# A change to a kernel

A Trainium2 kernel in raw Bass for eight cores. Each change is traced through the code before it is run; then its result is given, and at the end why.

## The inputs

From the reference program:

~~~python
D_MODEL = 1024
BATCH = 8
SEQ = 4096
DEPTH = 1
DEC_BATCH = 8
DEC_SEQ = 64
PAST_LEN = 1024
CHUNK = 64
Q_BLOCK = 128
CONV_WIDTH = 3
D_CONV = D_MODEL
N_HEADS = 16
QK_NOPE = 64
QK_ROPE = 32
V_HEAD = 64
Q_LORA = 512
KV_LORA = 256
ROPE_THETA = 10000.0
N_MEM = 256
MEM_HEADS = 4
MEM_HEAD_DIM = D_MODEL // MEM_HEADS
D_FF = 4 * D_MODEL
EPS = 1e-6
IN_COLS = 3 * D_CONV + Q_LORA + KV_LORA + QK_ROPE + 2 * D_MODEL
ATTN_SCALE = (QK_NOPE + QK_ROPE) ** -0.5
MEM_SCALE = MEM_HEAD_DIM ** -0.5
kernel_name = 'hybrid_shortconv_mla_stream_step'
def setup_inputs(seed: int = 0) -> dict:
    key = jax.random.key(seed)
    ks = jax.random.split(key, 32)
    def nrm(k, shape, scale):
        return jax.random.normal(k, shape, jnp.float32) * scale
    def gain(k, shape):
        return 1.0 + 0.01 * jax.random.normal(k, shape, jnp.float32)
    return {
        'x_prompt': nrm(ks[0], (BATCH, SEQ, D_MODEL), 1.0),
        'x_sample': nrm(ks[1], (DEC_BATCH, DEC_SEQ, D_MODEL), 1.0),
        'cache_conv': nrm(ks[2], (DEPTH, DEC_BATCH, CONV_WIDTH - 1, D_CONV), 1.0),
        'cache_ckv': nrm(ks[3], (DEPTH, DEC_BATCH, PAST_LEN, KV_LORA), 1.0),
        'cache_krope': nrm(ks[4], (DEPTH, DEC_BATCH, PAST_LEN, QK_ROPE), 1.0),
        'cache_mem_k': nrm(ks[5], (DEPTH, DEC_BATCH, N_MEM, MEM_HEADS, MEM_HEAD_DIM), 1.0),
        'cache_mem_v': nrm(ks[6], (DEPTH, DEC_BATCH, N_MEM, MEM_HEADS, MEM_HEAD_DIM), 1.0),
        'mem_prompt': nrm(ks[7], (BATCH, N_MEM, D_MODEL), 1.0),
        'g_mix': gain(ks[8], (DEPTH, D_MODEL)),
        'w_in': nrm(ks[9], (DEPTH, D_MODEL, IN_COLS), D_MODEL ** -0.5),
        'w_conv': nrm(ks[10], (DEPTH, CONV_WIDTH, D_CONV), CONV_WIDTH ** -0.5),
        'w_conv_out': nrm(ks[11], (DEPTH, D_CONV, D_MODEL), D_CONV ** -0.5),
        'g_q': gain(ks[12], (DEPTH, Q_LORA)),
        'w_uq': nrm(ks[13], (DEPTH, Q_LORA, N_HEADS * (QK_NOPE + QK_ROPE)), Q_LORA ** -0.5),
        'g_kv': gain(ks[14], (DEPTH, KV_LORA)),
        'w_ukv': nrm(ks[15], (DEPTH, KV_LORA, N_HEADS * (QK_NOPE + V_HEAD)), KV_LORA ** -0.5),
        'w_mla_out': nrm(ks[16], (DEPTH, N_HEADS * V_HEAD, D_MODEL), (N_HEADS * V_HEAD) ** -0.5),
        'w_mix_out': nrm(ks[17], (DEPTH, D_MODEL, D_MODEL), D_MODEL ** -0.5),
        'g_mem_q': gain(ks[18], (DEPTH, D_MODEL)),
        'g_mem_kv': gain(ks[19], (DEPTH, D_MODEL)),
        'w_qm': nrm(ks[20], (DEPTH, D_MODEL, MEM_HEADS * MEM_HEAD_DIM), D_MODEL ** -0.5),
        'w_km': nrm(ks[21], (DEPTH, D_MODEL, MEM_HEADS * MEM_HEAD_DIM), D_MODEL ** -0.5),
        'w_vm': nrm(ks[22], (DEPTH, D_MODEL, MEM_HEADS * MEM_HEAD_DIM), D_MODEL ** -0.5),
        'w_om': nrm(ks[23], (DEPTH, MEM_HEADS * MEM_HEAD_DIM, D_MODEL), D_MODEL ** -0.5),
        'g_mlp': gain(ks[24], (DEPTH, D_MODEL)),
        'w_up': nrm(ks[25], (DEPTH, D_MODEL, D_FF), D_MODEL ** -0.5),
        'w_down': nrm(ks[26], (DEPTH, D_FF, D_MODEL), D_FF ** -0.5),
        'g_final': gain(ks[27], (D_MODEL,)),
    }
~~~

## The kernel

This version passes the check below. Parts that the changes do not touch are left out, as marked.

~~~python
import numpy as np
from contextlib import ExitStack
import concourse.bass as bass
import concourse.mybir as mybir
from concourse.bass_utils import run_bass_kernel_spmd
F32 = mybir.dt.float32
BF16 = mybir.dt.bfloat16
ALU = mybir.AluOpType
AF = mybir.ActivationFunctionType
ENGS = ['pe', 'act', 'dve', 'pool', 'sp']
D = 1024
T = 4096
TS = 64
PAST = 1024
NH = 16
DFF = 4096
NMEM = 256
EPS = 1e-6
ATTN_SCALE = 96.0 ** -0.5
# ... lines 20 to 24 left out
class _Op:
    __slots__ = ('eng', 'fn', 'deps', 'is_dma', 'signal', 'sem', 'val', 'dma_j', 'carry', 'odd')
class Prog:
# ... lines 28 to 46 left out
        op.odd = odd
# ... lines 48 to 89 left out
    def run(self, wait_carry_on=None, final=False):
# ... lines 91 to 96 left out
        for e in ENGS:
            for op in self.ops[e]:
# ... lines 99 to 102 left out
                elif op.is_dma:
# ... lines 104 to 107 left out
                    self.dma_hist[e].append((op.sem, op.val))
# ... lines 109 to 117 left out
        for e in ENGS:
            for op in self.ops[e]:
                if op.is_dma:
                    if op.carry:
                        new_carry.append((op.sem, op.val))
# ... lines 123 to 136 left out
        with nc.Block() as block:
            hooks = {'pe': block.tensor, 'act': block.scalar, 'dve': block.vector,
                     'pool': block.gpsimd, 'sp': block.sync}
            def make(e):
                def body(eng):
# ... lines 142 to 151 left out
                    for op in self.ops[e]:
                        if op.is_dma and not op.odd and op.dma_j >= ring:
# ... lines 154 to 171 left out
class RR:
    def __init__(self, items):
        self.items = items
        self.i = 0
    def get(self):
        it = self.items[self.i % len(self.items)]
        self.i += 1
        return it
class Banks(RR):
    def __init__(self, items):
        RR.__init__(self, items)
        self.held = set()
    def get(self):
        for _ in range(len(self.items)):
            it = RR.get(self)
            if it[1] not in self.held:
                return it
        raise RuntimeError('no bank')
    def hold(self):
        it = self.get()
        self.held.add(it[1])
        return it
    def free(self, cell):
        self.held.discard(cell)
def build_program():
    nc = bass.Bass("TRN2", target_bir_lowering=False)
    def din(name, shape):
        return nc.dram_tensor(name, list(shape), F32, kind="ExternalInput").ap()
    def dout(name, shape):
        return nc.dram_tensor(name, list(shape), F32, kind="ExternalOutput").ap()
    def dint(name, shape):
        return nc.dram_tensor(name, list(shape), BF16, kind="Internal").ap()
    x_p = din("x_p", [T, D]); x_s = din("x_s", [TS, D])
    cckv = din("cckv", [PAST, 256]); ckr = din("ckr", [PAST, 32])
    cmk = din("cmk", [NMEM, D]); cmv = din("cmv", [NMEM, D]); memp = din("memp", [NMEM, D])
    w_in = din("w_in", [D, IN_COLS])
    w_conv_out = din("w_conv_out", [D, D]); g_q = din("g_q", [512]); w_uqn = din("w_uqn", [512, 1024])
# ... lines 209 to 214 stand in the diff
    identf = din("identf", [128, 128])
    maskc = din("maskc", [4, 3072])
    gcols_h = din("gcols_h", [128, 32])
    wconv_h = din("wconv_h", [128, 24])
    cconv_h = din("cconv_h", [128, 16])
    rt_tm = din("rt_tm", [T + TS, 64]); rt_c = din("rt_c", [128, T + TS]); rt_s = din("rt_s", [128, T + TS])
    y_p = dout("y_p", [T, D]); y_s = dout("y_s", [TS, D])
    nconv_p = dout("nconv_p", [128, 16]); nckv_p = dout("nckv_p", [T, 256]); nkr_p = dout("nkr_p", [T, 32])
    nmk_p = dout("nmk_p", [NMEM, D]); nmv_p = dout("nmv_p", [NMEM, D])
    nconv_s = dout("nconv_s", [128, 16]); nckv_s = dout("nckv_s", [TS, 256]); nkr_s = dout("nkr_s", [TS, 32])
# ... lines 225 to 269 left out
    qscr = dint("qscr", [4, 128, T])
    qsn_s = dint("qsn_s", [8, 128, TS])
    qsr_s = dint("qsr_s", [4, 128, TS])
    knsc = dint("knsc", [8, 128, T])
    vsc = dint("vsc", [8, 128, NH * 260])
    with ExitStack() as gs:
        P = Prog(nc, gs, dma_ring=DMA_RING)
        def dma(q, out, in_, reads, writes, carry=False, odd=False):
            P.emit(q, lambda e: e.dma_start(out=out, in_=in_), reads, writes, dma=True, carry=carry, odd=odd)
        def mm(out, lhsT, rhs, start, stop, reads, writes):
            P.emit('pe', lambda e: e.matmul(out, lhsT=lhsT, rhs=rhs, start=start, stop=stop), reads, writes)
        def mms(out, lhsT, rhs, start, stop, reads, writes):
            P.emit('pe', lambda e: e.matmul(out, lhsT=lhsT, rhs=rhs, start=start, stop=stop, skip_group_check=True),
                   reads, writes)
        def tr(out, in_, ident, reads, writes):
            P.emit('pe', lambda e: e.transpose(out, in_, ident), reads, writes)
        def act(out, in_, func, reads, writes, scale=1.0, bias=0.0, accum=None):
            if accum is None:
                P.emit('act', lambda e: e.activation(out=out, in_=in_, func=func, bias=bias, scale=scale), reads, writes)
            else:
                P.emit('act', lambda e: e.activation(out=out, in_=in_, func=func, bias=bias, scale=scale,
                                                     accum_out=accum), reads, writes)
        def tt(eng, out, in0, in1, op, reads, writes):
            P.emit(eng, lambda e: e.tensor_tensor(out=out, in0=in0, in1=in1, op=op), reads, writes)
        def ts(eng, out, in0, s1, op0, reads, writes):
            P.emit(eng, lambda e: e.tensor_scalar(out=out, in0=in0, scalar1=s1, scalar2=None, op0=op0), reads, writes)
# ... lines 296 to 298 left out
        def cp(eng, out, in_, reads, writes):
            if eng == 'act':
                P.emit('act', lambda e: e.copy(out=out, in_=in_), reads, writes)
            else:
                P.emit(eng, lambda e: e.tensor_copy(out=out, in_=in_), reads, writes)
        def mset(eng, ap, val, writes):
            P.emit(eng, lambda e: e.memset(ap, val), (), writes)
        def recip(out, in_, reads, writes):
            P.emit('dve', lambda e: e.reciprocal(out=out, in_=in_), reads, writes)
        def rstd_ops(m_ap, lnt_ap, rstd_ap, cell):
            act(lnt_ap, m_ap, AF.Ln, [cell], [cell], bias=EPS)
            act(rstd_ap, lnt_ap, AF.Exp, [cell], [cell], scale=-0.5)
        def gsb(name, shape, dt):
            return gs.enter_context(nc.sbuf_tensor(name, list(shape), dt))
        ident = gsb("ident", [128, 128], BF16)
        gcols = gsb("gcols", [128, 4, 8], F32)
        Kb = [gsb("Kb%d" % i, [100, T], BF16) for i in range(2)]
        memKTp = gsb("memKTp", [128, 8, NMEM], BF16)
        memVp = gsb("memVp", [128, 2, D], BF16)
# ... lines 318 to 322 left out
        oTs = gsb("oTs", [128, 8, TS], BF16)
        nTs = gsb("nTs", [128, 8, TS], BF16)
        with ExitStack() as sA:
            def sa(name, shape, dt):
                return sA.enter_context(nc.sbuf_tensor(name, list(shape), dt))
            w_insub = G1[:, 0:6400].rearrange("p (k c) -> p k c", k=8)
            w_uqn_sb = sa("w_uqn_sb", [128, 4, 1024], BF16)
            w_uqr_sb = sa("w_uqr_sb", [128, 4, 512], BF16)
            w_uqs_sb = sa("w_uqs_sb", [128, 4, 512], BF16)
            w_uk_sb = sa("w_uk_sb", [128, 2, 1024], BF16)
            w_uv_sb = sa("w_uv_sb", [128, 2, 1024], BF16)
            gq_b = G1[:, 6400:7424].bitcast(F32)
            gkv_b = G1[:, 7424:7936].bitcast(F32)
            ckvT_s = G3[:, :].rearrange("p (k c) -> p k c", k=2)
            XT = sa("xt", [128, 4, D], F32)
            XN = [sa("xn%d" % i, [128, D], BF16) for i in range(2)]
            junk = sa("junkA", [128, D], BF16)
            nTb = [sa("nT%d" % i, [128, 8, 512], BF16) for i in range(2)]
            CQN = [sa("cqn%d" % i, [128, 512], BF16) for i in range(2)]
            CQNT = [G2[:, 4160:6208].rearrange("p (k c) -> p k c", k=4), sa("cqnT1", [128, 4, 512], BF16)]
            CKVT = [G2[:, 6208:7232].rearrange("p (k c) -> p k c", k=2), sa("ckvT1", [128, 2, 512], BF16)]
            CKVO = [sa("ckvo%d" % i, [128, 4, 256], F32) for i in range(2)]
            CKVB = [G2[:, 7232 + 256 * i:7488 + 256 * i] for i in range(2)]
            KRO = [sa("kro%d" % i, [128, 4, 32], F32) for i in range(2)]
            KRP = [sa("krp%d" % i, [128, 96], BF16) for i in range(2)]
            RTM = [sa("rtm%d" % i, [128, 4, 64], F32) for i in range(2)]
            RFC = [sa("rfc%d" % i, [128, 512], F32) for i in range(2)]
# ... lines 350 to 356 stand in the diff
            T2 = sa("t2_", [128, 512], F32)
# ... lines 358 to 370 stand in the diff
            Q0 = G3[:, 0:2048].rearrange("p (h x) -> p h x", h=4)
            WMx = sa("wmx", [128, 8, 512], BF16)
            WM = [WMx, nTb[1]]
            psf = [sA.enter_context(nc.psum_tensor("psfA%d" % i, [128, 512], F32)) for i in range(6)]
            psb = [sA.enter_context(nc.psum_tensor("psbA%d" % i, [128, 1024], BF16)) for i in range(2)]
            PF = RR([(psf[i], 'psf%d' % i) for i in range(6)])
            PB = RR([(psb[i], 'psb%d' % i) for i in range(2)])
            tiles = [dict(x=x_s, TT=TS, rt0=T)]
            for k in range(8):
                tiles.append(dict(x=x_p[k * 512:(k + 1) * 512, :], TT=512, rt0=k * 512))
# ... lines 381 to 385 left out
            def load_x_to(n):
                while xload[0] < min(n, 33):
                    k = xload[0]
                    src = x_s if k == 0 else x_p[(k - 1) * 128:k * 128, :]
                    dma('sp', XT[0:src.shape[0], k % 4, :], src, [], [('xt', k % 4)])
# ... lines 391 to 404 left out
            dma('pool', ident[:], identf, [], ['ident'])
            dma('sp', gcols[:], gcols_h.rearrange("p (g c) -> p g c", g=4), [], ['gcols'], odd=True)
            for hf in range(2):
                dma('pool', w_insub[:, 4 * hf:4 * hf + 4, :],
                    w_in[512 * hf:512 * hf + 512, 3072:3872].rearrange("(kc p) c -> p kc c", p=128), [],
                    [('w_insub', hf)])
            dma('sp', gq_b[:], g_q.partition_broadcast(128), [], ['gq_b'], odd=True)
            dma('sp', gkv_b[:], g_kv.partition_broadcast(128), [], ['gkv_b'], odd=True)
            load_tabs(0)
            load_rf(0)
            load_tabs(1)
            load_rf(1)
            dma('pool', w_uqn_sb[:], w_uqn.rearrange("(kc p) c -> p kc c", p=128), [], ['w_uq'])
            dma('pool', w_uqr_sb[:], w_uqr.rearrange("(kc p) c -> p kc c", p=128), [], ['w_uqr'])
            dma('pool', w_uqs_sb[:], w_uqs.rearrange("(kc p) c -> p kc c", p=128), [], ['w_uqs'])
# ... lines 420 to 432 stand in the diff
                return 'act' if evi[0] % 2 == 0 else 'dve'
            def nrm_a1(it, s):
                TT, nsub, np_, b = geo(it)
                st = STAT[b]; stc = ('stat', b, s)
                k = xsub(it, s)
                xt = XT[0:np_, k % 4, :]; xtc = ('xt', k % 4)
                act(junk[0:np_, :], xt, AF.Square, [xtc], ['junkA', stc],
                    scale=1.0 / 32.0, accum=st[0:np_, s:s + 1])
                rstd_ops(st[0:np_, s:s + 1], st[0:np_, 12 + s:13 + s], st[0:np_, 24 + s:25 + s], stc)
            def nrm_a2(it, s):
# ... lines 443 to 445 left out
                xt = XT[0:np_, k % 4, :]; xtc = ('xt', k % 4)
                ts('dve', XN[s % 2][0:np_, :], xt, st[0:np_, 24 + s:25 + s], ALU.mult,
                   [xtc, stc], [('xn', s % 2)])
                load_x_to(k + 5)
            def nrm_b(it, s):
                TT, nsub, np_, b = geo(it)
                xn = XN[s % 2]; xnc = ('xn', s % 2)
                pt_, pc = PB.get()
                for c in range(8):
                    tr(pt_[:, c * 128:c * 128 + np_], xn[0:np_, c * 128:(c + 1) * 128], ident[0:np_, 0:np_],
                       [xnc, 'ident'], [pc])
                dst = nTs[:, :, 0:np_] if it == 0 else nTb[b][:, :, s * 128:s * 128 + np_]
                tt('dve', dst, pt_[:, :].rearrange("p (c t) -> p c t", c=8)[:, :, 0:np_],
                   gcols[:, 0, :].unsqueeze(2).broadcast_to([128, 8, np_]), ALU.mult,
# ... lines 460 to 464 left out
            def part_a(it, s):
                TT, nsub, np_, b = geo(it)
                nT = nTs if it == 0 else nTb[b]
                psA, cA = PF.get()
                psB, cB = PF.get()
                abank[(it, s)] = (psA, cA, psB, cB)
                for kc in range(8):
                    mm(psA[0:np_, 0:512], nT[:, kc, s * 128:s * 128 + np_], w_insub[:, kc, 0:512],
                       kc == 0, kc == 7, [('nT', b, s), ('w_insub', kc // 4)], [cA])
                for kc in range(8):
                    mm(psB[0:np_, 0:288], nT[:, kc, s * 128:s * 128 + np_], w_insub[:, kc, 512:800],
                       kc == 0, kc == 7, [('nT', b, s), ('w_insub', kc // 4)], [cB])
            def part_a1(it, s):
# ... lines 478 to 480 left out
                act(junk[0:np_, 0:512], psA[0:np_, 0:512], AF.Square, [cA], ['junkA', sc],
                    scale=512.0 ** -0.5, accum=sst[0:np_, 0:1])
                act(junk[0:np_, 0:256], psB[0:np_, 0:256], AF.Square, [cB], ['junkA', sc],
                    scale=1.0 / 16.0, accum=sst[0:np_, 1:2])
                rstd_ops(sst[0:np_, 0:2], sst[0:np_, 2:4], sst[0:np_, 4:6], sc)
            def part_a2(it, s):
# ... lines 487 to 490 left out
                stt('dve', cqn[0:np_, :], psA[0:np_, 0:512], sst[0:np_, 4:5], gq_b[0:np_, :],
                    ALU.mult, ALU.mult, [cA, sc, 'gq_b'], [cqc])
                ckvo = CKVO[b]; co = ('ckvo', b, s)
                stt('dve', ckvo[0:np_, s, :], psB[0:np_, 0:256], sst[0:np_, 5:6], gkv_b[0:np_, :],
                    ALU.mult, ALU.mult, [cB, sc, 'gkv_b'], [co])
                ta = TA[s % 2]; tac = ('ta', s % 2)
                tt('dve', ta[0:np_, 0:32], psB[0:np_, 256:288], RTM[b][0:np_, s, 0:32], ALU.mult,
                   [cB, ('rtm', b)], [tac])
                tt('dve', ta[0:np_, 32:64], psB[0:np_, 256:288], RTM[b][0:np_, s, 32:64], ALU.mult,
# ... lines 500 to 502 left out
                tt('pool', kro[0:np_, s, 16:32], ta[0:np_, 16:32], ta[0:np_, 32:48], ALU.add, [tac], [ko])
                ckvb = CKVB[s % 2]; ckc = ('ckvb', s % 2)
                cp('pool', ckvb[0:np_, :], ckvo[0:np_, s, :], [co], [ckc])
                krp = KRP[s % 2]; krc = ('krp', s % 2)
                cp('pool', krp[0:np_, 64:96], kro[0:np_, s, :], [ko], [krc])
            def part_b(it, s):
                TT, nsub, np_, b = geo(it)
                cqn = CQN[s % 2]; cqc = ('cqn', s % 2)
                pt_, pc = PB.get()
                for c in range(4):
                    tr(pt_[:, c * 128:c * 128 + np_], cqn[0:np_, c * 128:(c + 1) * 128], ident[0:np_, 0:np_],
                       [cqc, 'ident'], [pc])
                ckvb = CKVB[s % 2]; ckc = ('ckvb', s % 2)
                for c in range(2):
                    tr(pt_[:, 512 + c * 128:512 + c * 128 + np_], ckvb[0:np_, c * 128:(c + 1) * 128],
                       ident[0:np_, 0:np_], [ckc, 'ident'], [pc])
                krp = KRP[s % 2]; krc = ('krp', s % 2)
                tr(pt_[0:96, 768:768 + np_], krp[0:np_, :], ident[0:np_, 0:np_], [krc, 'ident'], [pc])
                cp('act', CQNT[b][:, :, s * 128:s * 128 + np_],
# ... lines 522 to 535 stand in the diff
                    dma('sp', out_ckv.rearrange("(s p) c -> p s c", p=np_), CKVO[b][0:np_, 0:nsub, :],
                        [('ckvo', b, q) for q in range(nsub)], [])
                    dma('sp', out_kr.rearrange("(s p) c -> p s c", p=np_), KRO[b][0:np_, 0:nsub, :],
# ... lines 539 to 552 stand in the diff
                    late.pop(0)()
                if fn is not None:
                    late.append(fn)
            def q_nope(it, pr):
                TT, nsub, np_, b = geo(it)
                ps1, c1 = PF.get()
                cells = [('cqnT', b, s) for s in range(nsub)]
                for kc in range(4):
                    mm(ps1[:, 0:TT], w_uqn_sb[:, kc, pr * 128:(pr + 1) * 128], CQNT[b][:, kc, 0:TT],
                       kc == 0, kc == 3, cells + ['w_uq'], [c1])
                qn, qnc, qnw = stage()
                cp('act', qn[:, 0:TT], ps1[:, 0:TT], [c1], qnw)
                dst = qsn_s[pr] if it == 0 else qscn[pr][:, (it - 1) * 512:it * 512]
                store(lambda: dma('act', dst, qn[:, 0:TT], [qnc], [('qscn', it, pr)]))
            def q_rope(it, qd):
                TT, nsub, np_, b = geo(it)
                ps1, c1 = PF.get()
                ps2, c2 = PF.get()
                cells = [('cqnT', b, s) for s in range(nsub)]
                for (ps, pc, w, wc) in ((ps1, c1, w_uqr_sb, 'w_uqr'), (ps2, c2, w_uqs_sb, 'w_uqs')):
                    for kc in range(4):
                        mm(ps[:, 0:TT], w[:, kc, qd * 128:(qd + 1) * 128], CQNT[b][:, kc, 0:TT],
                           kc == 0, kc == 3, cells + [wc], [pc])
                t1 = T1[qd % 2]; t2 = T2
                tt('dve', t1[:, 0:TT], ps1[:, 0:TT], RFC[b][:, 0:TT], ALU.mult, [c1, ('rfc', b)], [('t1', qd % 2)])
                tt('dve', t2[:, 0:TT], ps2[:, 0:TT], RFS[b][:, 0:TT], ALU.mult, [c2, ('rfs', b)], ['t2'])
                qr, qrc, qrw = stage()
                tt('pool', qr[:, 0:TT], t1[:, 0:TT], t2[:, 0:TT], ALU.add, [('t1', qd % 2), 't2'], qrw)
                dst = qsr_s[qd] if it == 0 else qscr[qd][:, (it - 1) * 512:it * 512]
                dma('sp', dst, qr[:, 0:TT], [qrc], [('qscr', it)])
            def k_pair(it, pr):
                b = it % 2
                ps1, c1 = PF.get()
                cells = [('ckvT', b, s) for s in range(4)]
                for kc in range(2):
                    mm(ps1[:, :], w_uk_sb[:, kc, pr * 128:(pr + 1) * 128], CKVT[b][:, kc, :], kc == 0, kc == 1,
                       cells + ['w_uk'], [c1])
                kn, kc_, knw = stage()
                cp('act', kn[:, :], ps1[:, :], [c1], knw)
                store(lambda: dma('act', knsc[pr][:, (it - 1) * 512:it * 512], kn[:, :], [kc_], [('knsc', it, pr)]))
            def v_sub(it, s):
                b = it % 2
                for hf in range(2):
                    ps1, c1 = PF.get()
                    for kc in range(2):
                        mm(ps1[:, :], CKVT[b][:, kc, s * 128:(s + 1) * 128], w_uv_sb[:, kc, hf * 512:(hf + 1) * 512],
                           kc == 0, kc == 1, [('ckvT', b, s), 'w_uv'], [c1])
                    cp(('dve', 'act')[hf], VT[b][:, hf * 8:hf * 8 + 8, s, 0:64],
                       ps1[:, :].rearrange("p (h d) -> p h d", d=64), [c1], [('vt', b, s, hf)])
                if s == 3:
                    dma('sp', vsc[it - 1], VT[b].rearrange("p h s c -> p (h s c)"),
                        [('vt', b, q, hf) for q in range(4) for hf in range(2)] + [('vt1', b)], [('vsc', it)])
            def fill(it, k, mid=None):
                q_nope(it, 2 * k)
                q_nope(it, 2 * k + 1)
                if it > 0:
                    k_pair(it, 2 * k)
                if mid is not None:
                    mid()
                q_rope(it, k)
                if it > 0:
                    k_pair(it, 2 * k + 1)
# ... lines 615 to 678 stand in the diff
                    tr(pt_[:, c * 64:(c + 1) * 64], Os[:, c * 128:(c + 1) * 128], ident[0:64, 0:64],
                       [('Os', 2 * c), ('Os', 2 * c + 1), 'ident'], [pc])
                cp('dve', oTs[:, :, :], pt_[:, 0:512].rearrange("p (c t) -> p c t", c=8), [pc], ['oTs'])
            memx = XT
            mnT = nTb[0]
            def mem_sample():
                mb = WMx[:, 0:4, :].rearrange("p (s a) b -> p s (a b)", s=2)
                dma('pool', mb, cmk.rearrange("(s p) d -> p s d", p=128), [], ['wmx'])
                dma('pool', memVs[:], cmv.rearrange("(s p) d -> p s d", p=128), [], ['memVs'])
            def mem_sample_t():
                mb = WMx[:, 0:4, :].rearrange("p (s a) b -> p s (a b)", s=2)
                for s in range(2):
                    pt_, pc = PB.get()
                    for c in range(8):
                        tr(pt_[:, c * 128:(c + 1) * 128], mb[:, s, c * 128:(c + 1) * 128], ident[:, :],
                           ['wmx', 'ident'], [pc])
                    cp('dve', memKTs[:, :, s * 128:(s + 1) * 128],
                       pt_[:, :].rearrange("p (c t) -> p c t", c=8), [pc], ['memKTs'])
            wmi = [0]
            wmq = []
            wmc = [['wmx'], [('nT', 1, q) for q in range(4)]]
            def load_wm(src, hf):
                k = wmi[0] % 2
                wmi[0] += 1
                dma('pool', WM[k][:], src[:, hf * 512:hf * 512 + 512].rearrange("(kc p) c -> p kc c", p=128), [],
                    wmc[k])
                wmq.append((WM[k], wmc[k]))
            def mem_prompt_x():
                for s in range(2):
                    dma('sp', memx[:, s, :], memp[s * 128:(s + 1) * 128, :], [], [('xt', s)])
            def mem_prompt_a():
                st = STAT[0]
                for s in range(2):
                    stc = ('stat', 0, s)
                    act(junk[:, :], memx[:, s, :], AF.Square, [('xt', s)], ['junkA', stc],
                        scale=1.0 / 32.0, accum=st[:, s:s + 1])
                    rstd_ops(st[:, s:s + 1], st[:, 12 + s:13 + s], st[:, 24 + s:25 + s], stc)
                    ts('dve', XN[s % 2][:, :], memx[:, s, :], st[:, 24 + s:25 + s], ALU.mult,
                       [('xt', s), stc], [('xn', s % 2)])
            def mem_prompt_t():
                for s in range(2):
                    pt_, pc = PB.get()
                    for c in range(8):
                        tr(pt_[:, c * 128:(c + 1) * 128], XN[s % 2][:, c * 128:(c + 1) * 128], ident[:, :],
                           [('xn', s % 2), 'ident'], [pc])
                    tt('dve', mnT[:, :, s * 128:(s + 1) * 128], pt_[:, :].rearrange("p (c t) -> p c t", c=8),
                       gcols[:, 3, :].unsqueeze(2).broadcast_to([128, 8, 128]), ALU.mult, [pc, 'gcols'],
                       [('nT', 0, s)])
            def mem_half(is_k, hf):
                base = 2 if is_k else 0
                wp, wc = wmq.pop(0)
                for s in range(2):
                    ps, pc = PF.get()
                    for kc in range(8):
                        mm(ps[:, :], mnT[:, kc, s * 128:(s + 1) * 128], wp[:, kc, :], kc == 0, kc == 7,
                           [('nT', 0, s)] + wc, [pc])
                    cp('act', XT[:, base + s, hf * 512:(hf + 1) * 512], ps[:, :], [pc], [('xt', base + s)])
            def mem_out(is_k):
                base = 2 if is_k else 0
                out = nmk_p if is_k else nmv_p
                if is_k:
# ... lines 740 to 746 stand in the diff
                for s in range(2):
                    pt_, pc = PB.get()
                    for c in range(8):
# ... lines 750 to 756 stand in the diff
                dma('sp', K0[64:96, :, :], Kb[0][64:96, 0:512].unsqueeze(1).broadcast_to([32, NH, 512]),
                    [('Kbr', 0)], ['K0r'])
                dma('sp', K0[96:100, :, :], maskb[:, 2560:3072].unsqueeze(1).broadcast_to([4, NH, 512]), ['maskb'], ['K0m'])
                dma('sp', Q0[0:64, :, :],
                    qscn[0:2].rearrange("c (two r) t -> r (c two) t", two=2)[:, :, 0:512],
                    [('qscn', 1, pr) for pr in range(2)], [('ckvT_s', t) for t in range(9)])
                dma('sp', Q0[64:96, :, :], qscr[0].rearrange("(f r) t -> r f t", f=4)[:, :, 0:512], [('qscr', 1)], ['Q0r'])
                dma('sp', Q0[96:100, :, :], maskb[:, 0:2048].rearrange("j (h q) -> j h q", h=4), ['maskb'], ['Q0m'])
                dma('sp', V0.rearrange("p h k c -> p (h k c)"), vsc[0], [('vsc', 1)],
                    [('vt', 1, q, hf) for q in range(4) for hf in range(2)] + [('vt1', 1)])
# ... lines 767 to 776 left out
            part_a2(0, 0)
            nrm_b(*sub_of(0))
            nrm_a2(*sub_of(1))
            nrm_a1(*sub_of(2))
            part_b(0, 0)
            nrm_b(*sub_of(1))
            nrm_a2(*sub_of(2))
# ... lines 784 to 800 stand in the diff
                it, s = sub_of(g)
                if s == 0 and it + 1 < NT:
                    load_tabs(it + 1)
                if g + 4 < NG:
                    nrm_a1(*sub_of(g + 4))
                part_a(it, s)
# ... lines 807 to 823 left out
                        queue += [(lambda m=None, i_=it - 1, k_=k: fill(i_, k_, m)) for k in range(4)]
                if s == 1 and it >= 2:
                    load_rf(it)
                if g >= 5 and side:
                    side.pop(0)()
                if g == 8:
# ... lines 830 to 846 stand in the diff
                    load_wm(w_km, 1)
            mem_prompt_a()
            while queue:
                queue.pop(0)(lambda: None)
            part_b(NT - 1, 3)
            mem_prompt_t()
# ... lines 853 to 855 left out
            while side:
                side.pop(0)()
# ... lines 858 to 870 left out
        with ExitStack() as sC:
# ... lines 872 to 885 left out
            for nm in ('hT', 'wT', 'mT'):
                act_set_s[nm] = sc_(nm + "_s", [128, 8, TS], BF16)
            HID = [G2[:, 4096 * i:4096 * i + 4096].rearrange("p (c x) -> p c x", c=8) for i in range(2)]
            HIDs = [sc_("hids%d" % i, [128, 8, TS], BF16) for i in range(2)]
# ... lines 890 to 908 left out
            RR_ = RR([(RC[i], ('RC', i)) for i in range(2)])
            TR = RR([(TMP[i], ('tmp', i)) for i in range(5)])
# ... lines 911 to 968 left out
            def load_q(gi):
# ... lines 970 to 973 left out
                t, h0 = heads[4 * gi]
# ... lines 975 to 1002 left out
            def attn_gen():
                for o, t in enumerate(ORDER):
                    n_kt = 4 * (t + 1)
                    items = []
# ... lines 1007 to 1011 left out
                    def s1(i):
                        h, kt = items[i]
# ... lines 1014 to 1036 left out
                    def s2(i):
                        h, kt = items[i]
# ... lines 1039 to 1048 left out
                        if kt == n_kt - 1:
                            rc, rcc = RR_.get()
# ... lines 1051 to 1121 left out
            def tile_gen(t):
# ... lines 1123 to 1294 left out
                for pt in parts:
# ... lines 1296 to 1299 left out
                    def memS(hm):
                        vj, vjc = VR.get()
                        ptm = vj[:, 0:512].bitcast(BF16).rearrange("p (k q) -> p k q", k=2)
                        ptc = vjc
# ... lines 1304 to 1313 left out
                    for hm in range(4):
                        ptm, ptc = nxt
# ... lines 1316 to 1322 left out
                        rcb, rcc = TR.get()
# ... lines 1324 to 1466 left out
def _rope_tables():
    half = 16
    inv = (np.float32(10000.0) ** (-np.arange(half, dtype=np.float32) / np.float32(half))).astype(np.float32)
    pos = np.concatenate([np.arange(T, dtype=np.float32), PAST + np.arange(TS, dtype=np.float32)])
    ang = (pos[:, None] * inv[None, :]).astype(np.float32)
    cos = np.cos(ang).astype(np.float32)
    sin = np.sin(ang).astype(np.float32)
    rt_tm = np.concatenate([cos, cos, sin, sin], axis=1).astype(np.float32)
    rt_c = np.ascontiguousarray(np.tile(np.concatenate([cos, cos], axis=1).T, (4, 1)))
    rt_s = np.ascontiguousarray(np.tile(np.concatenate([-sin, sin], axis=1).T, (4, 1)))
    return rt_tm, rt_c, rt_s
def _mask_rows():
    m = np.zeros((4, 3072), dtype=np.float32)
# ... lines 1480 to 1495 left out
def _prep(x_prompt, x_sample, cache_conv, cache_ckv, cache_krope, cache_mem_k, cache_mem_v, mem_prompt,
          g_mix, w_in, w_conv, w_conv_out, g_q, w_uq, g_kv, w_ukv, w_mla_out, w_mix_out,
          g_mem_q, g_mem_kv, w_qm, w_km, w_vm, w_om, g_mlp, w_up, w_down, g_final):
    f = lambda a: np.ascontiguousarray(np.asarray(a, dtype=np.float32))
    rt_tm, rt_c, rt_s = _rope_tables()
    w_uq0 = f(w_uq[0])
    idx = np.concatenate([np.concatenate([np.arange(h * 96 + 80, h * 96 + 96), np.arange(h * 96 + 64, h * 96 + 80)])
                          for h in range(NH)])
    w_uqs = np.ascontiguousarray(w_uq0[:, idx])
    idx_n = np.concatenate([np.arange(h * 96, h * 96 + 64) for h in range(NH)])
    idx_r = np.concatenate([np.arange(h * 96 + 64, h * 96 + 96) for h in range(NH)])
    w_uqn = np.ascontiguousarray(w_uq0[:, idx_n])
    w_uqr = np.ascontiguousarray(w_uq0[:, idx_r])
    ukv = f(w_ukv[0]).reshape(256, NH, 128)
# ... lines 1510 to 1515 stand in the diff
        w_km=f(w_km[0]), w_vm=f(w_vm[0]), w_om=f(w_om[0]), w_up=f(w_up[0]),
        w_down=f(w_down[0]), g_final=f(g_final), identf=np.eye(128, dtype=np.float32),
        rt_tm=rt_tm, rt_c=rt_c, rt_s=rt_s,
        gcols_h=np.ascontiguousarray(np.stack([f(g_mix[0]), f(g_mem_q[0]), f(g_mlp[0]), f(g_mem_kv[0])])
                                     .reshape(4, 8, 128).transpose(2, 0, 1).reshape(128, 32)),
        maskc=_mask_rows(),
        wconv_h=np.ascontiguousarray(f(w_conv[0]).reshape(3, 8, 128).transpose(2, 0, 1).reshape(128, 24)))
    in_maps = []
    for b in range(N_CORES):
        m = dict(shared)
        m.update(x_p=f(x_prompt[b]), x_s=f(x_sample[b]), cckv=f(cache_ckv[0, b]),
                 ckr=f(cache_krope[0, b]),
                 cconv_h=np.ascontiguousarray(f(cache_conv[0, b]).reshape(2, 8, 128).transpose(2, 1, 0).reshape(128, 16)), cmk=f(np.asarray(cache_mem_k[0, b]).reshape(NMEM, D)),
                 cmv=f(np.asarray(cache_mem_v[0, b]).reshape(NMEM, D)), memp=f(mem_prompt[b]))
        in_maps.append(m)
    return in_maps
def _gather(R):
    st = lambda k: np.stack([np.asarray(R[b][k], dtype=np.float32) for b in range(len(R))])
    cv = lambda k: np.ascontiguousarray(st(k).reshape(len(R), 128, 8, 2).transpose(0, 3, 2, 1).reshape(len(R), 2, D))
    y_prompt = st('y_p')
    y_sample = st('y_s')
    return (y_prompt, y_sample,
            cv('nconv_p')[None], st('nckv_p')[None], st('nkr_p')[None],
            st('nmk_p').reshape(1, N_CORES, NMEM, 4, 256), st('nmv_p').reshape(1, N_CORES, NMEM, 4, 256),
            cv('nconv_s')[None], st('nckv_s')[None], st('nkr_s')[None])
~~~

## The check

Each version is built for the chip and then run in the instruction-level simulator with its race detector on. The run must end, and the outputs must be finite and agree with the reference within bounds. A version can fail by a data race, a semaphore race, a deadlock, NaN or inf, wrong values, a read of memory that it has not written, or a refusal by the build. The simulator fills memory that was never written with NaN and refuses most reads of bytes that still belong to an earlier tile.

## Change 1, to the kernel above

~~~diff
--- before.py
+++ after.py
@@ -209,6 +209,7 @@
     w_uqr = din("w_uqr", [512, 512])
     w_uqs = din("w_uqs", [512, 512]); g_kv = din("g_kv", [256])
     w_uk = din("w_uk", [256, 1024]); w_uv = din("w_uv", [256, 1024])
+    w_ukt = din("w_ukt", [64, 4096])
     w_mla_out = din("w_mla_out", [D, D]); w_mix_out = din("w_mix_out", [D, D])
     w_qm = din("w_qm", [D, D]); w_km = din("w_km", [D, D]); w_vm = din("w_vm", [D, D]); w_om = din("w_om", [D, D])
     w_up = din("w_up", [D, DFF]); w_down = din("w_down", [DFF, D]); g_final = din("g_final", [D])
@@ -350,7 +351,6 @@
             RFS = [sa("rfs%d" % i, [128, 512], F32) for i in range(2)]
             STG = [sa("stg%d" % i, [128, 512], BF16) for i in range(6)]
             SG = RR([(STG[i], ('stg', i)) for i in range(6)])
-            fresh = set()
             VT = [sa("vt0", [128, NH, 4, 65], BF16),
                   G2[:, 0:4160].rearrange("p (h k c) -> p h k c", h=NH, k=4)]
             T1 = [sa("t1_%d" % i, [128, 512], F32) for i in range(2)]
@@ -358,13 +358,17 @@
             TA = [G2[:, 7744 + 128 * i:7872 + 128 * i].bitcast(F32) for i in range(2)]
             STAT = [sa("stat%d" % i, [128, 36], F32) for i in range(2)]
             SST = [sa("sst%d" % i, [128, 8], F32) for i in range(4)]
-            cckv_bf = sa("cckv_bf", [128, 8, 256], BF16)
-            ckr_pad = sa("ckr_pad", [128, 8, 96], BF16)
-            KsB = [sa("Ks%d" % i, [96, PAST + TS], BF16) for i in range(2)]
-            VsB = [sa("Vs%d" % i, [128, 9, 65], BF16) for i in range(2)]
-            Qs = sa("Qs", [96, NH, TS], BF16)
-            PTs = [sa("PTs%d" % i, [128, 9, TS], BF16) for i in range(2)]
-            RCs = [sa("RCs%d" % i, [64, 1], F32) for i in range(2)]
+            cckv1 = sa("cckv1", [128, 9, 257], BF16)
+            ckr_bf = sa("ckr_bf", [128, 8, 32], BF16)
+            KrS = sa("KrS", [32, PAST + TS], BF16)
+            Qs = sa("Qs", [64, NH, TS], BF16)
+            Qrs = sa("Qrs", [32, NH, TS], BF16)
+            QA = memVp
+            mkf = memKTp[:].rearrange("p a b -> p (a b)")
+            PTs = sa("PTs", [128, 9, 256], BF16)
+            RCs = [sa("RCs%d" % i, [128, 1], F32) for i in range(2)]
+            OC = [mkf[:, 256 * i:256 * i + 256] for i in range(2)]
+            OCT = [mkf[:, 512 + 256 * i:768 + 256 * i].rearrange("p (c t) -> p c t", c=2) for i in range(2)]
             Os = sa("Os", [64, D], BF16)
             K0 = G1[:, :].rearrange("p (h x) -> p h x", h=NH)
             V0 = G2[:, 0:4160].rearrange("p (h k c) -> p h k c", h=NH, k=4)
@@ -420,13 +424,14 @@
             dma('pool', w_uk_sb[:], w_uk.rearrange("(kc p) c -> p kc c", p=128), [], ['w_uk'])
             dma('pool', w_uv_sb[:], w_uv.rearrange("(kc p) c -> p kc c", p=128), [], ['w_uv'])
             dma('pool', maskb[:, :], maskc[:, :], [], ['maskb'])
-            mset('dve', ckr_pad[:], 0.0, ['ckr_pad'])
+            mset('dve', cckv1[:, :, 256:257], 1.0, ['cckv1'])
             for i in range(2):
                 mset('dve', KRP[i][:], 0.0, [('krp', i)])
                 mset('dve', VT[i][:, :, :, 64:65], 1.0, [('vt1', i)])
-                mset('dve', VsB[i][:, :, 64:65], 1.0, [('vs1', i)])
-            dma('pool', cckv_bf[:], cckv.rearrange("(t p) c -> p t c", p=128), [], ['cckv_bf'])
-            dma('pool', ckr_pad[:, :, 64:96], ckr.rearrange("(t p) c -> p t c", p=128), [], ['ckr_pad'], odd=True)
+            dma('pool', cckv1[:, 0:8, 0:256], cckv.rearrange("(t p) c -> p t c", p=128), [], ['cckv_bf'])
+            dma('pool', ckr_bf[:, :, :], ckr.rearrange("(t p) c -> p t c", p=128), [], ['ckr_bf'], odd=True)
+            wukT = WMx[0:64].rearrange("p k c -> p (k c)").rearrange("p (h c) -> p h c", h=NH)
+            dma('pool', wukT, w_ukt.rearrange("p (h c) -> p h c", h=NH), [], ['wmx'])
             evi = [0]
             def evac_eng():
                 evi[0] += 1
@@ -522,14 +527,18 @@
                    pt_[:, 0:512].rearrange("p (c t) -> p c t", c=4)[:, :, 0:np_], [pc], [('cqnT', b, s)])
                 if it == 0:
                     dst, cell = ckvT_s[:, :, PAST:PAST + np_], ('ckvT_s', 8)
-                    krd = [(KsB[i][64:96, PAST:PAST + np_], ('Ksr', i)) for i in range(2)]
+                    tr(pt_[0:32, 896:896 + np_], krp[0:np_, 64:96], ident[0:np_, 0:np_], [krc, 'ident'], [pc])
+                    cp('act', cckv1[0:np_, 8, 0:256], ckvb[0:np_, :], [ckc], ['cckv_new'])
                 else:
                     dst, cell = CKVT[b][:, :, s * 128:s * 128 + np_], ('ckvT', b, s)
                     col = (it - 1) * 512 + s * 128
                     krd = [(Kb[i][64:96, col:col + np_], ('Kbr', i)) for i in range(2)]
                 cp('dve', dst, pt_[:, 512:768].rearrange("p (c t) -> p c t", c=2)[:, :, 0:np_], [pc], [cell])
-                cp('dve', krd[0][0], pt_[64:96, 768:768 + np_], [pc], [krd[0][1]])
-                cp('act', krd[1][0], pt_[64:96, 768:768 + np_], [pc], [krd[1][1]])
+                if it == 0:
+                    cp('dve', KrS[0:32, PAST:PAST + np_], pt_[0:32, 896:896 + np_], [pc], [('KrS', 8)])
+                else:
+                    cp('dve', krd[0][0], pt_[64:96, 768:768 + np_], [pc], [krd[0][1]])
+                    cp('act', krd[1][0], pt_[64:96, 768:768 + np_], [pc], [krd[1][1]])
                 if s == nsub - 1:
                     out_ckv, out_kr = (nckv_s, nkr_s) if it == 0 else (
                         nckv_p[(it - 1) * 512:it * 512, :], nkr_p[(it - 1) * 512:it * 512, :])
@@ -539,14 +548,7 @@
                         [('kro', b, q) for q in range(nsub)], [], odd=True)
             def stage():
                 buf, c = SG.get()
-                w = [c] + (['cckv_bf'] if c in fresh else [])
-                fresh.discard(c)
-                return buf, c, w
-            def more_stages():
-                for i in range(4):
-                    v = cckv_bf[:, 2 * i:2 * i + 2, :].rearrange("p a b -> p (a b)")
-                    SG.items.append((v, ('stgx', i)))
-                    fresh.add(('stgx', i))
+                return buf, c, [c]
             late = []
             def store(fn):
                 while late:
@@ -615,64 +617,67 @@
                     v_sub(it, k)
                 if it == 0 and k == 3:
                     store(None)
-                    dma('sp', Qs[0:64, :, :], qsn_s.rearrange("c (two r) t -> r (c two) t", two=2),
+                    dma('sp', Qs[:, :, :], qsn_s.rearrange("c (two r) t -> r (c two) t", two=2),
                         [('qscn', 0, pr) for pr in range(8)],
                         ['Qs'])
-                    dma('sp', Qs[64:96, :, :], qsr_s.rearrange("c (f r) t -> r (c f) t", f=4), [('qscr', 0)],
+                    dma('sp', Qrs[:, :, :], qsr_s.rearrange("c (f r) t -> r (c f) t", f=4), [('qscr', 0)],
                         ['Qsr'], odd=True)
             def past_piece(t):
                 pt_, pc = PB.get()
                 for c in range(2):
-                    tr(pt_[:, c * 128:(c + 1) * 128], cckv_bf[:, t, c * 128:(c + 1) * 128], ident[:, :],
+                    tr(pt_[:, c * 128:(c + 1) * 128], cckv1[:, t, c * 128:(c + 1) * 128], ident[:, :],
                        ['cckv_bf', 'ident'], [pc])
-                tr(pt_[0:96, 256:384], ckr_pad[:, t, :], ident[:, :], ['ckr_pad', 'ident'], [pc])
-                cp(evac_eng(), ckvT_s[:, :, t * 128:(t + 1) * 128],
+                tr(pt_[0:32, 256:384], ckr_bf[:, t, :], ident[:, :], ['ckr_bf', 'ident'], [pc])
+                cp('dve', ckvT_s[:, :, t * 128:(t + 1) * 128],
                    pt_[:, 0:256].rearrange("p (c t) -> p c t", c=2), [pc], [('ckvT_s', t)])
-                cp('dve', KsB[0][64:96, t * 128:(t + 1) * 128], pt_[64:96, 256:384], [pc], [('Ksr', 0)])
-                cp('act', KsB[1][64:96, t * 128:(t + 1) * 128], pt_[64:96, 256:384], [pc], [('Ksr', 1)])
-            LS = PAST + TS
-            scells = [('ckvT_s', t) for t in range(9)]
-            def samp_kv(h):
-                i = h % 2
-                for kb in range(3):
-                    n = min(512, LS - kb * 512)
-                    ps1, c1 = PF.get()
-                    for kc in range(2):
-                        mm(ps1[0:64, 0:n], w_uk_sb[:, kc, h * 64:h * 64 + 64], ckvT_s[:, kc, kb * 512:kb * 512 + n],
-                           kc == 0, kc == 1, scells + ['w_uk'], [c1])
-                    cp(evac_eng(), KsB[i][0:64, kb * 512:kb * 512 + n], ps1[0:64, 0:n], [c1], [('Ksn', i, kb)])
-                for (g0, cnt, nk) in ((0, 8, 128), (8, 1, 64)):
-                    ps1, c1 = PF.get()
-                    for j in range(cnt):
-                        kt = g0 + j
-                        for kc in range(2):
-                            mm(ps1[0:nk, j * 64:(j + 1) * 64], ckvT_s[:, kc, kt * 128:kt * 128 + nk],
-                               w_uv_sb[:, kc, h * 64:h * 64 + 64], kc == 0, kc == 1, scells + ['w_uv'], [c1])
-                    cp(evac_eng(), VsB[i][0:nk, g0:g0 + cnt, 0:64],
-                       ps1[0:nk, 0:cnt * 64].rearrange("p (j d) -> p j d", d=64), [c1], [('Vs', i, g0)])
-            def samp_s(h):
-                i = h % 2
-                kcell = [('Ksn', i, kb) for kb in range(3)] + [('Ksr', i), 'Qs', 'Qsr']
-                pt = PTs[i]; ptc = ('pts', i)
+                cp('dve', KrS[0:32, t * 128:(t + 1) * 128], pt_[0:32, 256:384], [pc], [('KrS', t)])
+            def samp_qa():
+                for c in range(2):
+                    for hf in range(2):
+                        ps1, c1 = PF.get()
+                        for j in range(8):
+                            h = 8 * hf + j
+                            mms(ps1[:, j * 64:(j + 1) * 64], wukT[:, h, c * 128:(c + 1) * 128], Qs[:, h, :],
+                                True, True, ['wmx', 'Qs'], [c1])
+                        cp(('act', 'dve')[hf], QA[:, c, hf * 512:(hf + 1) * 512], ps1[:, :], [c1], [('QA', hf)])
+            def samp_s(q, grp):
                 ps1, c1 = PF.get()
-                for kt in range(8):
-                    mms(ps1[:, kt * 64:(kt + 1) * 64], KsB[i][0:96, kt * 128:(kt + 1) * 128], Qs[0:96, h, :],
-                        True, True, kcell, [c1])
-                act(pt[:, 0:8, :], ps1[:, :].rearrange("p (k q) -> p k q", k=8), AF.Exp, [c1], [ptc], scale=ATTN_SCALE)
-                ps2, c2 = PF.get()
-                mm(ps2[0:64, 0:64], KsB[i][0:96, 1024:1088], Qs[0:96, h, :], True, True, kcell, [c2])
-                act(pt[0:64, 8, :], ps2[0:64, 0:64], AF.Exp, [c2], [ptc], scale=ATTN_SCALE)
-            def samp_o(h):
-                i = h % 2
-                pt = PTs[i]; ptc = ('pts', i)
-                ps3, c3 = PF.get()
+                cols = slice(256 * q, 256 * q + 256)
+                for i, kt in enumerate(grp):
+                    nk = 128 if kt < 8 else 64
+                    ks = slice(kt * 128, kt * 128 + nk)
+                    o = ps1[0:nk, 256 * i:256 * i + 256]
+                    rd = [('ckvT_s', kt), ('KrS', kt), ('QA', q // 2), 'Qsr']
+                    mms(o, ckvT_s[:, 0, ks], QA[:, 0, cols], True, False, rd, [c1])
+                    mms(o, ckvT_s[:, 1, ks], QA[:, 1, cols], False, False, rd, [c1])
+                    mms(o, KrS[0:32, ks], Qrs[:, 4 * q:4 * q + 4, :].rearrange("p h t -> p (h t)"), False, True, rd, [c1])
+                n = len(grp)
+                nk = 128 if grp[0] < 8 else 64
+                act(PTs[0:nk, grp[0]:grp[0] + n, :], ps1[0:nk, 0:256 * n].rearrange("p (k q) -> p k q", k=n),
+                    AF.Exp, [c1], [('pts', grp[0])], scale=ATTN_SCALE)
+            def samp_av(q, qb):
+                ps1, c1 = PF.get()
                 for kt in range(9):
                     nk = 128 if kt < 8 else 64
-                    mm(ps3[0:64, 0:65], pt[0:nk, kt, :], VsB[i][0:nk, kt, :], kt == 0, kt == 8,
-                       [ptc, ('Vs', i, 0), ('Vs', i, 8), ('vs1', i)], [c3])
-                rc = RCs[i]; rcc = ('rcs', i)
-                recip(rc[:, :], ps3[0:64, 64:65], [c3], [rcc])
-                ts('dve', Os[:, h * 64:(h + 1) * 64], ps3[0:64, 0:64], rc[:, 0:1], ALU.mult, [c3, rcc], [('Os', h)])
+                    mm(ps1[:, 0:257], PTs[0:nk, kt, qb * 128:(qb + 1) * 128], cckv1[0:nk, kt, :], kt == 0, kt == 8,
+                       [('pts', kt - kt % 2), 'cckv_bf', 'cckv1', 'cckv_new'], [c1])
+                rc = RCs[qb]; rcc = ('rcs', qb)
+                recip(rc[:, :], ps1[:, 256:257], [c1], [rcc])
+                ts('dve', OC[qb][:, :], ps1[:, 0:256], rc[:, 0:1], ALU.mult, [c1, rcc], [('OC', qb)])
+            def samp_ot(qb):
+                pt_, pc = PB.get()
+                for c in range(2):
+                    tr(pt_[:, c * 128:(c + 1) * 128], OC[qb][:, c * 128:(c + 1) * 128], ident[:, :],
+                       [('OC', qb), 'ident'], [pc])
+                cp('dve', OCT[qb][:, :, :], pt_[:, 0:256].rearrange("p (c t) -> p c t", c=2), [pc], [('OCT', qb)])
+            def samp_uv(q, qb):
+                h0 = 4 * q + 2 * qb
+                ps1, c1 = PF.get()
+                for hh in range(2):
+                    for c in range(2):
+                        mms(ps1[0:64, hh * 64:(hh + 1) * 64], OCT[qb][:, c, hh * 64:(hh + 1) * 64],
+                            w_uv_sb[:, c, (h0 + hh) * 64:(h0 + hh) * 64 + 64], c == 0, c == 1, [('OCT', qb), 'w_uv'], [c1])
+                cp('act', Os[:, h0 * 64:h0 * 64 + 128], ps1[0:64, 0:128], [c1], [('Os', h0), ('Os', h0 + 1)])
             def samp_fin():
                 pt_, pc = PB.get()
                 for c in range(8):
@@ -740,7 +745,8 @@
                     for s in range(2):
                         cp('dve', XN[s][:, :], XT[:, base + s, :], [('xt', base + s)], [('xn', s)])
                 else:
-                    cp('dve', memVp[:], XT[:, 0:2, :], [('xt', 0), ('xt', 1)], ['memVp'])
+                    cp('dve', memVp[:], XT[:, 0:2, :], [('xt', 0), ('xt', 1)],
+                       ['memVp', ('QA', 0), ('QA', 1)])
                 dma('sp', out.rearrange("(s p) d -> p s d", p=128), XT[:, base:base + 2, :],
                     [('xt', base), ('xt', base + 1)], [])
             def mem_kT():
@@ -750,7 +756,8 @@
                         tr(pt_[:, c * 128:(c + 1) * 128], XN[s][:, c * 128:(c + 1) * 128], ident[:, :],
                            [('xn', s), 'ident'], [pc])
                     cp('act', memKTp[:, :, s * 128:(s + 1) * 128],
-                       pt_[:, :].rearrange("p (c t) -> p c t", c=8), [pc], ['memKTp'])
+                       pt_[:, :].rearrange("p (c t) -> p c t", c=8), [pc],
+                       ['memKTp'] + [(n, i) for n in ('OC', 'OCT') for i in range(2)])
             def attn_pre():
                 dma('sp', K0[0:64, :, :], knsc.rearrange("c (two r) t -> r (c two) t", two=2)[:, :, 0:512],
                     [('knsc', 1, pr) for pr in range(8)], [('w_insub', 0), ('w_insub', 1), 'gq_b', 'gkv_b'])
@@ -784,17 +791,16 @@
             nrm_a1(*sub_of(3))
             queue = []
             conv_todo = list(early)
-            side = [(lambda t=t: past_piece(t)) for t in range(8)]
-            side.append(lambda: samp_kv(0))
-            def samp_step(h):
-                if h < NH:
-                    samp_s(h)
-                if h >= 1:
-                    samp_o(h - 1)
-                if h + 1 < NH:
-                    samp_kv(h + 1)
-            for h in range(NH + 1):
-                side.append(lambda h=h: samp_step(h))
+            side = [(lambda t=t: (past_piece(2 * t), past_piece(2 * t + 1))) for t in range(4)]
+            side.append(samp_qa)
+            for q in range(4):
+                side.append(lambda q=q: (samp_s(q, (0, 1)), samp_s(q, (2, 3)), samp_s(q, (4, 5)),
+                                         (samp_ot(1), samp_uv(q - 1, 0)) if q else None))
+                side.append(lambda q=q: (samp_s(q, (6, 7)), samp_s(q, (8,)), samp_uv(q - 1, 1) if q else None))
+                side.append(lambda q=q: samp_av(q, 0))
+                side.append(lambda q=q: (samp_ot(0), samp_av(q, 1)))
+            side.append(lambda: (samp_uv(3, 0), samp_ot(1)))
+            side.append(lambda: samp_uv(3, 1))
             side.append(lambda: samp_fin())
             NG = 4 * (NT - 1)
             for g in range(NG):
@@ -830,17 +836,15 @@
                     for i in range(2):
                         dma('sp', Kb[i][96:100, :].rearrange("j (a b) -> j a b", a=8),
                             maskb[:, 2048:2560].unsqueeze(1).broadcast_to([4, 8, 512]), ['maskb'], [('Km', i)])
-                if g == 14:
-                    more_stages()
                 if g % 3 == 0 and g >= 6 and conv_todo:
                     n = conv_todo.pop(0)
                     dma('pool', pan_dst[n].rearrange("p (kc c) -> p kc c", kc=8),
                         pan_src(n).rearrange("(kc p) c -> p kc c", p=128), [], [('wsc', n)], carry=True)
                 if g == NG - 3:
                     mem_prompt_x()
-                if it == 2 and s == 3:
+                if it == 3 and s == 3:
                     mem_sample()
-                if it == 4 and s == 3:
+                if it == 5 and s == 3:
                     mem_sample_t()
                 if it == NT - 2 and s == 3:
                     load_wm(w_km, 0)
@@ -1510,6 +1514,7 @@
     w_uk = np.ascontiguousarray(ukv[:, :, 0:64].reshape(256, 1024))
     w_uv = np.ascontiguousarray(ukv[:, :, 64:128].reshape(256, 1024))
     shared = dict(
+        w_ukt=np.ascontiguousarray(ukv[:, :, 0:64].transpose(2, 1, 0).reshape(64, 4096)),
         w_in=f(w_in[0]), w_conv_out=f(w_conv_out[0]), g_q=f(g_q[0]),
         w_uqn=w_uqn, w_uqr=w_uqr, w_uqs=w_uqs, g_kv=f(g_kv[0]), w_uk=w_uk, w_uv=w_uv, w_mla_out=f(w_mla_out[0]),
         w_mix_out=f(w_mix_out[0]), w_qm=f(w_qm[0]),
~~~

### Trace

1. Hunks in order.
- New DRAM input `w_ukt` [64, 4096].
- `fresh` and `more_stages` go; `stage()` returns `[c]`; `SG` stays at six buffers.
- New tiles `cckv1` [128,9,257], `ckr_bf`, `KrS` [32,1088], `Qs` and `Qrs` split, one `PTs` [128,9,256], `RCs` [128,1]; `QA` aliases `memVp`; `OC` and `OCT` alias `memKTp`.
- Setup: memset of column 256 (cell `'cckv1'`), DMA of columns 0:256 (`'cckv_bf'`), `wukT` into `WMx[0:64]` (`'wmx'`).
- `part_b`, it 0: extra transpose to `pt_[0:32, 896:960]`, copies into `cckv1[.., 8, ..]` and `KrS`.
- `fill`: loads of `Qs` and `Qrs`.
- `past_piece` rewritten; `samp_qa`, `samp_s`, `samp_av`, `samp_ot`, `samp_uv` new, on `PF` and `PB` banks.
- `mem_out`, `mem_kT`: alias cells added to the writes.
- New `side` list; `mem_sample` at it 3, `mem_sample_t` at it 5.
- Host: `w_ukt` transposed.

2. Side schedule. The list has 4 + 1 + 16 + 2 + 1 = 24 entries, one popped per trip from `g >= 5`. `past_piece` pairs run at g = 5..8 and `samp_qa` at g = 9. For q = 0..3 the entries run at g = 10+4q..13+4q, then g = 26, 27, and `samp_fin` at 28. `NG = 4 * (NT - 1)` = 32, so all are popped inside the loop. `sub_of` is left out; nine tiles and 32 trips give g = 0..3 for it 1. The point at which `fill(0, 3)` loads `Qs` is also left out; the old first reader of `Qs` was entry 9 (g = 14), the new one is g = 9, after the four fills of tile 0 are queued on the first trips.

3. `WMx` lifetime. Does `mem_sample` overwrite `wukT` before `samp_qa` reads it? `it == 3 and s == 3` is g = 11, after g = 9. Its DMA writes `'wmx'`, which the `mms` in `samp_qa` list as a read, so the write follows them. `mem_sample_t` (g = 19) reads `'wmx'`; `load_wm` at `it == NT - 2` (g = 27) writes `wmc[0] = ['wmx']`. One cell covers these four users.

4. `samp_qa`. lhsT `wukT[:, h, c*128:...]` is [64,128], rhs `Qs[:, h, :]` is [64,64], both at partition 0; output [128,64] at columns j*64. Host layout: `transpose(2, 1, 0)` gives [d, h, c], which matches `p (h c)`. Each matmul is start and stop; the Trainium skill, PSUM — Partial Sum Buffer, says a start clears bits and leaves data, so the earlier seven blocks survive. `QA[:, c, hf*512:]` holds column h*64+t. Both c copies write `('QA', hf)` from one engine, and `samp_s` reads `('QA', q // 2)` for columns 256q..256q+255, which lie in half q//2.

5. `samp_s`. For q = 0, grp (0,1): group i = 0 fills columns 0:256 with three matmuls (K = 128, 128, 32), then group i = 1 starts at 256:512. The first group is finished before the second start clears the bank's bits, so no partial sum is lost. The K = 32 matmul starts at partition 0, so no second row tile position writes the bank. For grp (8,): `ks` = 1024:1088, output `ps1[0:64, 0:256]`, Exp into `PTs[0:64, 8, :]`, cell `('pts', 8)`. `KrS` columns 0:1024 come from `past_piece` as `('KrS', t)`, and 1024:1088 from `part_b` as `('KrS', 8)`. `Qrs` view `r (c f) t` gives head 4c+f, 32 rows each.

6. `samp_av` cells. kt − kt%2 gives 0,0,2,2,4,4,6,6,8, exactly the `grp[0]` values written. `samp_av(q, 0)` and `(q, 1)` both run before `samp_s(q+1, ...)` rewrites `PTs`, under the same cells. The output has 257 fp32 columns, within one bank. At kt = 8 only partitions 0:64 are read: `cckv1[0:64, 8, 0:256]` from `'cckv_new'`, column 256 from the memset. Rows are two heads × 64 tokens; column 256 is a sum of exponentials, positive, so `recip` is finite.

7. `OC`/`OCT` order. g = 12: av(0,0) writes OC0. g = 13: ot(0) writes OCT0, av(0,1) writes OC1. g = 14: ot(1), uv(0,0). g = 15: uv(0,1). g = 16: av(1,0). g = 17: ot(0) rewrites OCT0 after uv(0,0) has read it. Last trip: g = 25 ot(0), av(3,1); g = 26 uv(3,0), ot(1); g = 27 uv(3,1). All sixteen `('Os', h)` are written before `samp_fin`. `mkf` ranges 0:256, 256:512, 512:768, 768:1024 are disjoint, and `mem_kT` and `mem_out` name the alias cells in their writes.

8. `cckv1` column 256 against columns 0:256. Row pitch is 257 bf16 = 514 bytes; the memset touches bytes 512–513 of each row, the DMA bytes 0–511 of rows 0..7, the ScalarE copy row 8. These writers carry different cells and touch disjoint bytes. Odd rows start at a 2-byte boundary, which meets the element-size rule in the Trainium skill, SBUF — State Buffer.

9. PSUM readers in `part_b`, it 0. All transposes write cell `pc`, including the added one. ScalarE reads `pt_[:, 0:512]` for `CQNT`; VectorE reads `pt_[:, 512:768]` and now `pt_[0:32, 896:960]`. The tile is 1024 bf16 = 2 KiB, one bank, so these two engines share bank and quadrant; the PSUM page says even read against read collides. How `Prog.emit` orders two readers of a PSUM cell is left out. The change removes a ScalarE reader for it 0 and makes `past_piece` VectorE only, so it adds no new engine pair. Transpose outputs start at columns 896 and 256 with even counts, whole words.

10. `cp('act', cckv1[0:np_, 8, 0:256], ckvb, [ckc], ...)` reads `ckvb` after the Pool copy under `ckc`; the next Pool write to that buffer names the same cell. The transpose input `krp[0:64, 64:96]` is written under `krc`.

11. Removed blocks. The extra stages go with their first-use cell `'cckv_bf'`, so `cckv1` is never reused. With six stages, `store` defers one DMA by one call; between `stage()` and the flush only a few stages are taken (two q_nope, k_pair, q_rope), fewer than six. `Q0` over `G3` writes all nine `('ckvT_s', t)`, which `samp_s` reads; `'Q0r'` and `'Q0m'` (partitions 64:100) do not name them, and where `attn_pre` is called is left out. The last `ckvT_s` read is now g = 23, earlier than the old `samp_kv(15)`.

12. Space per partition. Removed: 4096 + 1536 + 4352 + 2340 + 2304 = 14628 bytes. Added: 4626 + 512 + 2176 + 2048 + 4608 = 13970. `Qs` is unchanged at 2048. Usage shrinks.

13. Weighing. No certain fault appears in the printed lines. The possible ones, by rank: the `Qs` load emitted later than g = 9 in omitted lines, then the omitted treatment of PSUM readers. The riskiest new access is `mem_sample` overwriting `wukT` in `WMx`, closed by `['wmx', 'Qs']` in the reads of `samp_qa` with the move to `it == 3`. The absorbed form computes the same attention with bf16 intermediates, so the version is expected to pass.

Verdict before the run: it passes the check (chance of passing: 72 in 100).

### Result

The version failed with a data race.

~~~text
RaceCondition: Single-core race (core 0)
WRITE(cckv1) without proper synchronization with prior op WRITE(cckv1) which is DVE instruction #1, but this WRITE is only synchronized with DVE instructions through #0. The current op is SDMA packets on SWDGE queue 0 (qPoolDynamic) engines 0,1,2,3,4,5,6,7,8,9,10,11,12,13,14,15 (#9 on engine 0).
The two writes touch different bytes of one aligned 4-byte SBUF block, which the hardware read-modify-writes as a unit.
Prior Instruction I-4385 : DVE Memset out=[dt.bfloat16@cckv1_set+256:[[2313, 128], [257, 9]]] mode=Const constant=16256  update:S[s_dve]++1
Current Instruction I-5369 :  PL DMACopy out=[dt.bfloat16@cckv1_set:[[2313, 128], [257, 8], [1, 256]]] in=[dt.float32@cckv_set:[[256, 128], [32768, 8], [1, 256]]] queue=qPoolDynamic mode=Copy oob_is_err=True cce_op=AluOpType.bypass single_packet=False ant_dge_precooked=False  update:S[d_pool_9]+=16
~~~

## Trying a fix

The message sets the `cckv1` DMA (Pool queue, columns 0:256, row step 257) against the DVE memset of column 256. The bytes differ, as step 8 counts, but an aligned 4-byte block is rewritten as a unit. Rows are 514 bytes apart. Column 256 of an even row t below 8 shares its block with column 0 of row t+1; in an odd row it shares with column 255 of the same row. The cells `'cckv1'` and `'cckv_bf'` differ, so the DMA does not wait for the memset. The allocation `[128, 9, 257]` set this off. A repair can order the writers or separate their blocks. A pitch of 258 separates them for every writer, row 8's ScalarE copy included; the matmul must then still take 257 columns. No other new tile mixes a DMA and an engine writer in one block.

~~~diff
--- before.py
+++ after.py
@@ -359,5 +359,5 @@
             STAT = [sa("stat%d" % i, [128, 36], F32) for i in range(2)]
             SST = [sa("sst%d" % i, [128, 8], F32) for i in range(4)]
-            cckv1 = sa("cckv1", [128, 9, 257], BF16)
+            cckv1 = sa("cckv1", [128, 9, 258], BF16)
             ckr_bf = sa("ckr_bf", [128, 8, 32], BF16)
             KrS = sa("KrS", [32, PAST + TS], BF16)
@@ -660,5 +660,5 @@
                 for kt in range(9):
                     nk = 128 if kt < 8 else 64
-                    mm(ps1[:, 0:257], PTs[0:nk, kt, qb * 128:(qb + 1) * 128], cckv1[0:nk, kt, :], kt == 0, kt == 8,
+                    mm(ps1[:, 0:257], PTs[0:nk, kt, qb * 128:(qb + 1) * 128], cckv1[0:nk, kt, 0:257], kt == 0, kt == 8,
                        [('pts', kt - kt % 2), 'cckv_bf', 'cckv1', 'cckv_new'], [c1])
                 rc = RCs[qb]; rcc = ('rcs', qb)
~~~

Rows become 516 bytes apart, so columns 0:256 fill whole blocks and column 256 shares its block only with the unused column 257, which the sliced matmul never reads. The tile grows by 18 bytes per partition, from 4626 to 4644, well inside the 658 bytes that step 12 found saved. The remaining risk is a second fault hidden behind this early one, such as the order of the `Qs` load, which rests on left-out lines. Chance of passing: 80 in 100.

The patched version passed the check.

The pass confirms that the 258-element pitch cures the race for this tile in the simulator; the patched version was not run on a chip. It adds no order and gives up 18 bytes per partition. Column 257 stays unwritten, which is harmless because the matmul reads `0:257`. The try's pairing of columns assumes a tile base on a 4-byte boundary, which the pass bears out: two bytes off, the memset would still share a block with the DMA.

## Why change 1 failed

The deciding rule comes from the message: an engine writer and a DMA that write different bytes in one aligned 4-byte SBUF block need an order. Before the change, `ckr_pad`'s memset and DMA shared a cell, which gave them one, and `cckv_bf` had no ones-column. The Trainium skill, SBUF — State Buffer, reports exact bytes for element-aligned accesses; that concerns legal starts, so harm on a chip is unsettled.

The trace in hindsight. Step 8 stood on the fault and closed it: "These writers carry different cells and touch disjoint bytes." It took byte-disjoint writes as safe and cited the element-size rule, which concerns whether an operand start is legal, not two unordered writers. Different cells was the warning, not the closure.

Step 13's "No certain fault appears in the printed lines" is therefore false: the two cells leave out the wait whatever the left-out lines of the schedule hold. Its choice of `mem_sample` overwriting `wukT` as "the riskiest new access" is wrong too: that write is ordered by `'wmx'`, while the DMA into `cckv1` had no order after the memset. Its other suspicions, the timing of the `Qs` load and two engines reading one PSUM bank, concern lines that the patched version keeps unchanged. The sums in step 12 recount correctly.

To carry over. When an SBUF tile of 1- or 2-byte elements is filled by two writers under different cells, such as a memset ones-column and a DMA, compute each boundary's byte offset modulo 4. An engine writer and a DMA that meet inside one aligned 4-byte block need an order between them or a layout, such as a padded row pitch, that separates them.
